# A change to a kernel

A Trainium2 kernel in Tile. Each change is traced through the code before it is run; then its result is given, and at the end why.

## The inputs

From the reference program:

~~~python
D_MODEL = 1024
BATCH = 1
SEQ = 2048
DEPTH = 1
A_HEADS = 8
A_HEAD_DIM = 64
A_WIDTH = A_HEADS * A_HEAD_DIM
DECAY_LORA = 64
ICLR_LORA = 64
DECAY_SCALE = 0.6065306597
GN_EPS = 64e-5
B_HEADS = 8
QK_NOPE_DIM = 64
QK_ROPE_DIM = 32
V_HEAD_DIM = 64
Q_LORA_RANK = 256
KV_LORA_RANK = 128
B_WIDTH = B_HEADS * V_HEAD_DIM
ROPE_THETA = 10000.0
Q_BLOCK = 128
NORM_EPS = 1e-6
N_BRANCHES = 2
SHIFT_COLS = 3 * A_WIDTH + DECAY_LORA + ICLR_LORA
IN_COLS = SHIFT_COLS + A_WIDTH + Q_LORA_RANK + KV_LORA_RANK + QK_ROPE_DIM + B_WIDTH + N_BRANCHES * D_MODEL
kernel_name = 'hybrid_rwkv7_mla_gated_block'
_drawn_inputs = setup_inputs
def setup_inputs(seed: int = 0) -> dict:
    key = jax.random.key(seed)
    ks = jax.random.split(key, 24)
    n = lambda i, shape, s=1.0: s * jax.random.normal(ks[i], shape, jnp.float32)
    x = n(0, (BATCH, SEQ, D_MODEL))
    positions = (jnp.arange(SEQ, dtype=jnp.int32)[None, :]
                 + jax.random.randint(ks[1], (BATCH, 1), 0, 1024, dtype=jnp.int32))
    return {
        'x': x,
        'positions': positions,
        'g_pre': 1.0 + n(2, (D_MODEL,), 0.05),
        'w_in': n(3, (D_MODEL, IN_COLS), D_MODEL ** -0.5),
        'b_gate': n(4, (N_BRANCHES * D_MODEL,), 0.01),
        'mu_shift': jax.random.uniform(ks[5], (SHIFT_COLS,), jnp.float32),
        'w0': n(6, (A_WIDTH,), 0.5),
        'w_decay_up': n(7, (DECAY_LORA, A_WIDTH), 0.1),
        'a0': n(8, (A_WIDTH,), 0.5),
        'w_iclr_up': n(9, (ICLR_LORA, A_WIDTH), 0.5 * ICLR_LORA ** -0.5),
        'k_k': 0.85 + n(10, (A_WIDTH,), 0.05),
        'k_a': 1.0 + n(11, (A_WIDTH,), 0.05),
        'r_k': n(12, (A_HEADS, A_HEAD_DIM), 0.1),
        'gn_gain': 1.0 + n(13, (A_WIDTH,), 0.05),
        'gn_bias': n(14, (A_WIDTH,), 0.01),
        'w_out_a': n(15, (A_WIDTH, D_MODEL), A_WIDTH ** -0.5),
        'g_q': 1.0 + n(16, (Q_LORA_RANK,), 0.05),
        'w_uq': n(17, (Q_LORA_RANK, B_HEADS * (QK_NOPE_DIM + QK_ROPE_DIM)), Q_LORA_RANK ** -0.5),
        'g_kv': 1.0 + n(18, (KV_LORA_RANK,), 0.05),
        'w_ukv': n(19, (KV_LORA_RANK, B_HEADS * (QK_NOPE_DIM + V_HEAD_DIM)), KV_LORA_RANK ** -0.5),
        'w_out_b': n(20, (B_WIDTH, D_MODEL), B_WIDTH ** -0.5),
        'w_o': n(21, (D_MODEL, D_MODEL), D_MODEL ** -0.5),
        'g_post': 1.0 + n(22, (D_MODEL,), 0.05),
    }
def setup_inputs(seed=0):
    import zlib
    import numpy as np
    out = dict(_drawn_inputs(seed))
    spreads = {}
    factors = {'b_gate': 8.0,
     'k_k': 48.352,
     'gn_bias': 64.0,
     'g_q': 8.0,
     'g_kv': 8.0,
     'w0': 3.061,
     'w_decay_up': 6.136,
     'w_iclr_up': 2.937,
     'k_a': 8.0,
     'r_k': 2.729,
     'gn_gain': 8.0}
    for name, (base, spread) in spreads.items():
        noise = np.random.default_rng([zlib.crc32(name.encode()), seed]).standard_normal(out[name].shape)
        drawn = base * np.exp(spread * noise) if base else spread * noise
        out[name] = __import__('jax').numpy.asarray(drawn.astype(out[name].dtype))
    for name, factor in factors.items():
        out[name] = (out[name] * factor).astype(out[name].dtype)
    return out
~~~

## The kernel

This version passes the check below. Parts that the changes do not touch are left out, as marked.

~~~python
import math
from contextlib import ExitStack
import concourse.bass as bass
import concourse.tile as tile
from concourse import mybir
from concourse.masks import make_identity
from concourse._compat import with_exitstack
F32 = mybir.dt.float32
F32R = mybir.dt.float32r
I32 = mybir.dt.int32
BF16 = mybir.dt.bfloat16
AF = mybir.ActivationFunctionType
ALU = mybir.AluOpType
AX = mybir.AxisListType
PSUM = bass.MemoryType.PSUM
DRAM = bass.MemoryType.DRAM
P = 128
D = 1024
KC = D // P
HD = 64
NP = 4
# ... lines 22 to 24 left out
C_FEAT, C_ZA, C_CQ, C_CKV, C_KPE, C_ZB, C_G = 0, 1664, 2176, 2432, 2560, 2592, 3104
# ... lines 26 to 33 left out
def f32(ap):
    return ap.bitcast(F32)
# ... lines 36 to 38 left out
def hybrid_layer(ctx, tc, x, positions, g_pre, w_in, b_gate, mu_shift, w0, w_decay_up, a0, w_iclr_up, k_k, k_a,
                 r_k, gn_gain, gn_bias, w_out_a, g_q, w_uq, g_kv, w_ukv, w_out_b, w_o, g_post, out):
    nc = tc.nc
    V, A, G, PE = nc.vector, nc.scalar, nc.gpsimd, nc.tensor
    T = x.shape[0]
    NS = T // 512
    NT = T // P
    cp = ctx.enter_context(tc.tile_pool(name="cp", bufs=1))
# ... lines 47 to 49 left out
    st = ExitStack()
    sb = st.enter_context(tc.tile_pool(name="p1", bufs=1, reuse_waits="tile"))
    pp = st.enter_context(tc.tile_pool(name="p1s", bufs=1, reuse_waits="tile", space=PSUM))
    pst = ExitStack()
    sa = pst.enter_context(tc.tile_pool(name="p1a", bufs=1, reuse_waits="tile"))
    ppa = pst.enter_context(tc.tile_pool(name="p1as", bufs=1, reuse_waits="tile", space=PSUM))
    est = ExitStack()
    se = est.enter_context(tc.tile_pool(name="p1e", bufs=1, reuse_waits="tile", side="right"))
    x0 = []
    for i, (pool, tag, bufs) in enumerate(((sa, "xt", 2), (sa, "xt", 2), (sb, "AR", 2), (se, "Qg", 1))):
# ... lines 60 to 73 left out
        G.affine_select(out=mask[r * HD:(r + 1) * HD, 0:HD], in_=mask[r * HD:(r + 1) * HD, 0:HD],
                        pattern=[[1, HD]], compare_op=ALU.is_gt, fill=0.0, base=0, channel_multiplier=-1)
        G.affine_select(out=mask[r * HD:(r + 1) * HD, HD:P], in_=mask[r * HD:(r + 1) * HD, HD:P],
                        pattern=[[1, HD]], compare_op=ALU.is_ge, fill=0.0, base=0, channel_multiplier=-1)
    osel = cp.tile([P, NS, HD], F32, name="osel")
# ... lines 79 to 114 left out
        G.affine_select(out=nbias, in_=nbias, pattern=[[0, 1]], compare_op=ALU.not_equal, fill=EPS, base=-r,
                        channel_multiplier=1)
# ... lines 117 to 119 left out
        G.affine_select(out=losgn[32 * r:32 * r + 32], in_=losgn[32 * r:32 * r + 32], pattern=[[0, 1]],
                        compare_op=ALU.is_ge, fill=0.0, base=-16, channel_multiplier=1)
# ... lines 122 to 150 left out
    def dtile(name, shape, dt=F32):
        return dr.tile(shape, dt, name=name)
# ... lines 153 to 155 left out
    d_kr = dtile("d_kr", [32, 2, T], F32R)
    d_ya = {(p, s): dtile(f"d_ya{p}_{s}", [P, 512]) for p in range(NP) for s in range(NS)}
    d_ob = {(p, s): dtile(f"d_ob{p}_{s}", [P, 512]) for p in range(NP) for s in range(NS)}
# ... lines 159 to 161 left out
    d_x = {(s, k): dtile(f"d_x{s}_{k}", [P, 4, 512]) for s in range(NS - 1) for k in range(4)}
    d_zg = {(s, i): dtile(f"d_zg{s}_{i}", [P, 512]) for s, n in ((NS - 1, 24), (NS - 2, 18)) for i in range(n)}
    d_lat = {(i, s): dtile(f"d_lat{i}_{s}", [P, 512]) for i in range(3) for s in range(NS)}
    def make_xT(pool, psp, ptag, pbufs, s, g_rep, Xs):
        XH, XL = Xs
        for i in range(4):
# ... lines 168 to 177 left out
            if s:
                G.tensor_scalar(ss, ss, 1.0 / D, EPS, op0=ALU.mult, op1=ALU.add)
                G.tensor_tensor(rstd, ss, mhalf[:, 0:1], op=ALU.pow)
            else:
                V.tensor_scalar(ss, ss, 1.0 / D, EPS, op0=ALU.mult, op1=ALU.add)
                A.activation(ss, ss, AF.Sqrt)
                V.reciprocal(rstd, ss)
            V.scalar_tensor_tensor(xt, xt, rstd, g_rep, op0=ALU.mult, op1=ALU.mult)
            for k in range(2):
                pt = psp.tile([P, 512], F32, name="xps", tag=ptag, bufs=pbufs)
                for c in range(4):
                    PE.transpose(pt[:, c * P:(c + 1) * P], xt[:, (4 * k + c) * P:(4 * k + c + 1) * P], ident)
                pv = pt.rearrange("p (c t) -> p c t", c=4)
                hi = XH[:, 4 * k:4 * k + 4, i * P:(i + 1) * P]
                A.copy(hi, pv)
                V.tensor_tensor(XL[:, 4 * k:4 * k + 4, i * P:(i + 1) * P], pv, f32(hi), op=ALU.subtract)
        if s < NS - 1:
            for k in range(4):
                nc.sync.dma_start(d_x[s, k], f32(Xs[k // 2][:, k % 2 * 4:k % 2 * 4 + 4, :]))
    def load_xT(Xs, s):
        for k in range(4):
            G.dma_start(Xs[k // 2][:, k % 2 * 4:k % 2 * 4 + 4, :], d_x[s, k])
# ... lines 200 to 224 stand in the diff
            t = slice(i * 512 // cut, (i + 1) * 512 // cut)
            mm3(ps[:, t], [(w[c], (XH[:, c, t], XL[:, c, t])) for c in range(KC)])
    with st:
        lora = []
        for nm, wsrc, base in (("wd", w_decay_up, 0), ("wa", w_iclr_up, 64)):
            raw = sa.tile([P, 512], F32, name="lraw", tag="fsh", bufs=2)
            for r in range(2):
                nc.sync.dma_start(raw[r * HD:(r + 1) * HD, :], wsrc)
            w1 = se.tile([P, 512], F32R, name=f"{nm}1", bufs=1)
            w2 = se.tile([P, 512], F32R, name=f"{nm}2", bufs=1)
            G.tensor_copy(w1, raw)
            G.memset(f32(w2), 0.0)
            G.tensor_tensor(w2[base:base + HD, :], raw[base:base + HD, :], f32(w1[base:base + HD, :]),
                            op=ALU.subtract)
            lora.append((w1, w2))
# ... lines 240 to 246 left out
        def shift(ps, j):
            mf = sa.tile([P, 512], F32, name="mf", tag="mf", bufs=2)
            A.mul(mf, ps, col("mu", j))
            f = sa.tile([P, 512], F32, name="fsh", tag="fsh", bufs=2)
            V.scalar_tensor_tensor(f[:, 1:512], ps[:, 1:512], dcol(OMU, j), mf[:, 0:511], op0=ALU.mult, op1=ALU.add)
# ... lines 252 to 259 stand in the diff
        def rope_tables():
            W = [P, NT, 16]
            posi = se.tile([P, NT], I32, name="posi", tag="Qg", bufs=1)
            nc.sync.dma_start(posi, positions.rearrange("(t p) -> p t", p=P), allow_slow_non_contiguous=True)
# ... lines 264 to 272 left out
            for k, step in enumerate((65536.0, 64.0)):
                pt = se.tile(W, F32, name=f"part{k}", tag="rf", bufs=2)
                m = MAGIC * step
                V.tensor_scalar(pt, rest, m, m, op0=ALU.add, op1=ALU.subtract)
                nr = se.tile(W, F32, name=f"rest{k}", tag="sqe", bufs=2)
                V.tensor_tensor(nr, rest, pt, op=ALU.subtract)
                V.tensor_scalar(pt, pt, 1.0 / step, None, op0=ALU.mult)
                parts.append((pt, step))
# ... lines 281 to 285 left out
            def reduce_turns(t):
                V.tensor_scalar(tmp2, t, MAGIC, MAGIC, op0=ALU.add, op1=ALU.subtract)
                V.tensor_tensor(t, t, tmp2, op=ALU.subtract)
            from fractions import Fraction
            inv2pi = Fraction(0.15915494309189533577) + Fraction(-9.839338337591243e-18)
            for pt, step in parts:
# ... lines 292 to 302 left out
            V.tensor_scalar(hpart, rest, MAGIC / 1024.0, MAGIC / 1024.0, op0=ALU.add, op1=ALU.subtract)
# ... lines 304 to 307 left out
            for h in (h1, h2, h3):
                V.tensor_scalar(tmp, hpart, h, None, op0=ALU.mult)
                reduce_turns(tmp)
                V.tensor_tensor(frac, frac, tmp, op=ALU.add)
            V.tensor_scalar(tmp, rest, float(inv2pi), None, op0=ALU.mult)
            V.tensor_tensor(frac, frac, tmp, op=ALU.add)
# ... lines 314 to 321 left out
            V.tensor_scalar(frac, frac, 0.25, None, op0=ALU.add)
# ... lines 323 to 331 left out
            for s in range(NS):
                pr = pp.tile([P, 512], F32, name="pr", tag="e", bufs=1)
                for i in range(4):
                    PE.transpose(pr[:, i * P:(i + 1) * P], cs[:, s * 4 + i, :], ident)
                rt = sb.tile([P, 512], F32, name="rt", tag="bs", bufs=1)
                A.copy(rt, pr)
                nc.sync.dma_start(d_rope[:, s * 512:(s + 1) * 512], rt)
        def proj_seg(s):
            make_xT(sa, ppa, "pj", 2, s, g_rep, X)
# ... lines 341 to 361 stand in the diff
                yield
# ... lines 363 to 376 stand in the diff
            rb = sa.tile([P, 512], F32, name="rb", tag="fsh", bufs=2)
            V.tensor_tensor(ra[0:32], ps[0:32, :], rt[0:32, :], op=ALU.mult)
            V.tensor_tensor(rb[0:32], ps[32:64, :], rt[32:64, :], op=ALU.mult)
            G.tensor_tensor(ra[0:32], ra[0:32], rb[0:32], op=ALU.add)
            kr = [sa.tile([P, 512], F32R, name=f"kr{k}", tag="mf", bufs=2) for k in range(2)]
            split(kr[0][0:32], kr[1][0:32], ra[0:32], G, G)
            for k in range(2):
                G.dma_start(d_kr[:, k, cols_], kr[k][0:32])
            yield
        def gates_seg():
            xs = NS - 1
            for s, i in d_zg:
                if s != xs:
                    xs = s
                    load_xT(X, s)
                ps = pj()
                c0 = (C_ZA, C_ZB, C_G, C_G + 4 * P, C_G + 8 * P, C_G + 12 * P)[i // 4] + (i % 4) * P
                proj(ps, wtile(c0), X)
                th = sa.tile([P, 512], F32, name="thg", tag="mf", bufs=2)
                if i < 8:
                    A.activation(th, ps, AF.Tanh, scale=0.5)
                    V.scalar_tensor_tensor(th, th, 1.0, ps, op0=ALU.add, op1=ALU.mult)
# ... lines 399 to 401 left out
                yield
        def uv_new():
            return sb.tile([P, 2, NP, HD], F32, name="uv", tag="uv", bufs=5)
        def elem(hs, E):
# ... lines 406 to 411 left out
            n2 = pp.tile([P, 512], F32, name="n2", tag="e", bufs=1)[:, 0:256]
            kfs = []
            for p in range(NP):
# ... lines 415 to 419 left out
                PE.matmul(n2[32 * p:32 * p + 32, :], lhsT=s_hd, rhs=sq, start=True, stop=(p >= 2),
                          skip_group_check=True)
            lats = []
            for i in range(3):
# ... lines 424 to 429 left out
                PE.matmul(n2[32 * w:32 * w + 32, :], lhsT=(s_cq, s_kv)[w], rhs=sq, start=False, stop=(i >= 1),
                          skip_group_check=True)
# ... lines 432 to 440 left out
            for i in range(3):
                f = lats[i]
                bc = pp.tile([P, 512], F32, name="bc", tag="e", bufs=1)
# ... lines 444 to 449 left out
            hl = [se.tile([P, 256], F32R, name=f"hl{k}", tag=f"hl{k}", bufs=1) for k in range(2)]
# ... lines 451 to 511 left out
        def zblock(hs, E, c):
            Z = zm(hs, c)
            for h in range(2):
# ... lines 515 to 519 left out
                for j in range(2):
                    r = slice(h * HD + 32 * j, h * HD + 32 * j + 32)
                    q0 = j * 32 + h * 16 + 4 * c
# ... lines 523 to 532 left out
        def tokmaj(hs, E):
# ... lines 534 to 545 left out
            for i in range(2):
# ... lines 547 to 549 left out
                for c2 in range(2):
                    for h in range(2):
                        dst = uvs[2 * i + c2][(1 - h) * HD:(2 - h) * HD, h, :, :]
                        src = pv[c2 * HD:(c2 + 1) * HD, :, h * HD:(h + 1) * HD]
# ... lines 554 to 558 left out
        def invert(hs, E):
# ... lines 560 to 569 left out
            X = E["X"] = Xinv[hs % 2]
# ... lines 571 to 581 left out
        def merge(hs, E):
            X = E["X"]
# ... lines 584 to 607 left out
        def chunk(hs, E, c, nu):
            Z, X, uv, pcs = zm(hs, c), E["X"], E["uv"][c], E["pcs"]
# ... lines 610 to 738 left out
        sv = vst.enter_context(tc.tile_pool(name="pv", bufs=1, reuse_waits="tile", side="right"))
        sk = kst.enter_context(tc.tile_pool(name="pk", bufs=1, reuse_waits="tile", side="right"))
        nmask2 = sv.tile([P, 2, P], F32R, name="nmask2")
        ident2 = sv.tile([P, 2, P], F32R, name="ident2")
        for k, (dst, op, fill) in enumerate(((nmask2, ALU.is_ge, -1e30), (ident2, ALU.not_equal, 1.0))):
# ... lines 744 to 750 left out
            A.copy(dst, half)
        identr = sv.tile([P, P], F32R, name="identr")
        A.copy(identr, ident)
        Vt = [sk.tile([P, NT, 3 * P], F32, name="Vt0"), sv.tile([P, NT, P], F32, name="Vt1", tag="vt1", bufs=1)]
        kvl = sk.tile([P, 2, T], F32R, name="kvl")
        for s in range(NS):
            G.dma_start(kvl[:, :, s * 512:(s + 1) * 512], d_kv[s])
        wv3 = w_ukv.rearrange("k (h n) -> k h n", n=P)
        kws, qws = {}, {}
        def attn_weights(p, pool, bufs):
            kraw = pool.tile([P, 2, HD], F32, name="kraw", tag="kraw", bufs=1)
            nc.sync.dma_start(kraw, wv3[:, 2 * p:2 * p + 2, 0:HD])
            kwh = pool.tile([P, P], F32R, name="kwh", tag="kwh", bufs=1)
            kwl = pool.tile([P, P], F32R, name="kwl", tag="kwl", bufs=1)
            split(kwh, kwl, kraw.rearrange("p h n -> p (h n)"), A, V)
            kws[p], qws[p] = (kwh, kwl), []
            hq = [w_uq[:, (2 * p + h) * 96:(2 * p + h + 1) * 96] for h in range(2)]
            for pieces in ([(HD * h, HD, hq[h][:, 0:HD]) for h in range(2)],
# ... lines 769 to 771 left out
                qws[p].append(load_w(pool, None, 2, P, bufs=bufs, tag="wq", pieces=pieces))
# ... lines 773 to 776 left out
        split(vh, vl, vraw, A, V)
        run(step(NH))
        for t in range(NT):
            ps = pp.tile([P, 512], F32, name="pv2", **(dict(tag="z", bufs=2) if t % 3 else dict(tag="e", bufs=1)))
            ts_ = slice(t * P, (t + 1) * P)
            mm3(ps, [((kvl[:, 0, ts_], kvl[:, 1, ts_]), (vh, vl))])
            A.copy(Vt[0][:, t, :], ps[:, 0:3 * P])
            V.tensor_copy(Vt[1][:, t, :], ps[:, 3 * P:512])
        run(gates_seg())
        pst.close()
        NQ = 3
        sw = kst.enter_context(tc.tile_pool(name="pw", bufs=1, reuse_waits="tile", side="right"))
# ... lines 789 to 811 stand in the diff
        def load_cq(g, pool):
            t = pool.tile([P, 2, 2, 512], F32R, name="cqt", tag="cqt", bufs=1)
            G.dma_start(t, d_cq[g])
            return t
        def load_rt(g, pool):
            t = pool.tile([P, 512], F32, name="rt", tag="rt", bufs=2)
            nc.sync.dma_start(t, d_rope[:, g * 512:(g + 1) * 512])
            return t
# ... lines 820 to 856 stand in the diff
                for c in range(g + 1):
                    w = 512 if c < g else (j + 1) * P
                    ks_ = slice(c * 512, c * 512 + w)
# ... lines 860 to 871 stand in the diff
            m1 = sb.tile([P, 2, 4], F32, name="m1", tag="m1", bufs=2)
            V.tensor_reduce(m1, mx[:, :, :, 0:g + 1], axis=AX.X, op=ALU.max)
            mh = sb.tile([P, 2, 4], F32R, name="mh", tag="mh", bufs=2)
            V.tensor_scalar(mh, m1, -1.0, None, op0=ALU.mult)
# ... lines 876 to 882 stand in the diff
        key_tiles(kp, 0)
        qst = ExitStack()
        sq = qst.enter_context(tc.tile_pool(name="pq", bufs=1, reuse_waits="tile", side="right"))
        Q0 = q_tiles(sq, "x")
        with tc.tile_pool(name="pks", bufs=1, reuse_waits="tile", space=PSUM) as ppk:
            for _ in queries(0, Q0, sq, ppk, "pk", 1, load_cq(0, sq), load_rt(0, sq)):
                pass
    first.close()
    scale = 1.0 / math.sqrt(96.0)
# ... lines 892 to 897 stand in the diff
        G.memset(bself, 0.0)
        for g in range(NS):
            for h in range(2):
                sl = bself[h * HD:(h + 1) * HD, g, h * HD:(h + 1) * HD]
                for k in (0, 32):
                    G.affine_select(out=sl, in_=sl, pattern=[[0, HD]], compare_op=ALU.not_equal, fill=1.0, base=-g - k,
                                    channel_multiplier=1)
        G.tensor_copy(bsel, bself)
# ... lines 906 to 925 stand in the diff
                diag = kb >= 4 * g
                for k, (kt, qt, n) in enumerate(((kh, QH, HD), (kh, QL, HD), (kl, QH, HD), (KR4, QR, HD),
# ... lines 928 to 998 stand in the diff
        gp_rep = sb.tile([P, D], F32, name="gp_rep")
        nc.sync.dma_start(gp_rep, g_post.rearrange("(o n) -> o n", o=1).to_broadcast([P, D]))
        def pj():
            return pp.tile([P, 512], F32, name="pj3", tag="pj", bufs=2)
        def t_(name, bufs=2):
            return sb.tile([P, 512], F32, name=name, tag=name, bufs=bufs)
# ... lines 1005 to 1010 stand in the diff
            B = []
            for br, c0, dsrc in ((0, C_ZA, d_ya), (1, C_ZB, d_ob)):
                BH = sb.tile([P, NP, 512], F32R, name=f"BH{br}", tag=f"BH{br}", bufs=1)
                BL = sb.tile([P, NP, 512], F32R, name=f"BL{br}", tag=f"BL{br}", bufs=1)
                for p in range(NP):
                    y = t_("yin")
                    nc.sync.dma_start(y, dsrc[p, s])
                    th = t_("th3")
                    if (s, 4 * br + p) in d_zg:
# ... lines 1020 to 1026 stand in the diff
                    split(BH[:, p, :], BL[:, p, :], y, A, e3)
                B.append((BH, BL))
            MH = sb.tile([P, KC, 512], F32R, name="MH", tag="MH", bufs=1)
            ML = sb.tile([P, KC, 512], F32R, name="ML", tag="ML", bufs=1)
            for m in range(KC):
                prods = []
                for br, wsrc in ((0, w_out_a), (1, w_out_b)):
                    tg = t_("tg")
                    if (s, 8 + br * KC + m) in d_zg:
                        nc.sync.dma_start(tg, d_zg[s, 8 + br * KC + m])
# ... lines 1037 to 1046 stand in the diff
                    prods.append(tg)
                G.tensor_tensor(prods[0], prods[0], prods[1], op=ALU.add)
                split(MH[:, m, :], ML[:, m, :], prods[0], A, G)
            nx = [t for t in order[si + 1:] if (t, 23) not in d_zg][:1]
            if nx and nx[0] != xs:
                xs = nx[0]
                load_xT(X, xs)
            h2 = [sb.tile([P, D], F32, name=f"h2{i}", tag=f"h2{i}", bufs=1) for i in range(4)]
            ss = sb.tile([P, 4, 2], F32, name="ss3", tag="ss3", bufs=2)
            s4 = sb.tile([P, 4], F32, name="s4", tag="s4", bufs=2)
            for n in range(2):
# ... lines 1058 to 1069 stand in the diff
                    mm3(po, [((MH[:, c, is_], ML[:, c, is_]), ws[c]) for c in range(KC)])
                    sq = pp.tile([P, 512], F32, name="sq3", tag="tr", bufs=2)
                    A.activation(sq, po, AF.Square, accum_out=ss[:, i, n:n + 1])
                    V.tensor_copy(h2[i][:, ns_], po)
# ... lines 1074 to 1076 left out
                    G.tensor_tensor(si_, ss[:, i, 0:1], ss[:, i, 1:2], op=ALU.add)
                    G.tensor_scalar(si_, si_, 1.0 / D, 4.0 * EPS, op0=ALU.mult, op1=ALU.add)
                    G.tensor_tensor(si_, si_, mhalf[:, 0:1], op=ALU.pow)
                    tt = s * 4 + i
                    for k in range(2):
                        ks_ = slice(k * 512, (k + 1) * 512)
                        hk = h2[i][:, ks_]
                        xr = ring[:, (2 * i + k) % 4, :]
                        nc.sync.dma_start(xr, x[tt * P:(tt + 1) * P, ks_])
                        V.scalar_tensor_tensor(hk, hk, si_, gp_rep[:, ks_], op0=ALU.mult, op1=ALU.mult)
                        (V if k else G).tensor_tensor(hk, hk, xr, op=ALU.add)
                        nc.sync.dma_start(out[tt * P:(tt + 1) * P, ks_], hk)
    vst.close()
_INS = ['x', 'positions', 'g_pre', 'w_in', 'b_gate', 'mu_shift', 'w0', 'w_decay_up', 'a0', 'w_iclr_up', 'k_k', 'k_a',
        'r_k', 'gn_gain', 'gn_bias', 'w_out_a', 'g_q', 'w_uq', 'g_kv', 'w_ukv', 'w_out_b', 'w_o', 'g_post']
_FLAT = {'x': (2048, 1024), 'positions': (2048,), 'r_k': (512,)}
def kernel(**inputs):
    import numpy as _np
    import concourse.bacc as _bacc
    from concourse.bass_utils import run_bass_kernel_spmd as _run
    nc = _bacc.Bacc("TRN2", target_bir_lowering=False, num_devices=1)
    arrays, args = {}, []
    for name in _INS:
# ... lines 1100 to 1103 left out
        args.append(nc.dram_tensor(f"in_{name}_dram", a.shape, mybir.dt.from_np(a.dtype), kind="ExternalInput").ap())
    args.append(nc.dram_tensor("out_0_dram", (2048, 1024), F32, kind="ExternalOutput").ap())
    with tile.TileContext(nc, schedule_with_timeline_sim=True) as tc:
        hybrid_layer(tc, *args)
    r = _run(nc, [arrays], core_ids=[0])
    return r.results[0]["out_0_dram"].reshape(1, 2048, 1024)
~~~

## The check

Each version is built for the chip and then run in the instruction-level simulator with its race detector on. The run must end, and the outputs must be finite and agree with the reference within bounds. A version can fail by a data race, a semaphore race, a deadlock, NaN or inf, wrong values, a read of memory that it has not written, or a refusal by the build. The simulator fills memory that was never written with NaN and refuses most reads of bytes that still belong to an earlier tile. Tile gives a tile its slot at its first write; tiles of one tag take their slots in the order in which the code first writes them, while other ready work may be reordered; a deadlock over slots is found when the kernel is built.

## Change 1, to the kernel above

~~~diff
--- before.py
+++ after.py
@@ -200,25 +200,34 @@
     def split(hi, lo, src, ehi, elo):
         (ehi.copy if ehi is A else ehi.tensor_copy)(hi, src)
         elo.tensor_tensor(lo, src, f32(hi), op=ALU.subtract)
-    def load_w(pool, src, nk, n, elo=None, bufs=3, tag="w", pieces=None, raws=2):
+    d_w = {}
+    def load_w(pool, src, nk, n, elo=None, bufs=3, tag="w", pieces=None, raws=2, key=None, keep=True):
         res = []
+        kept = d_w.get(key)
+        if key is not None and kept is None and keep:
+            d_w[key] = dtile(f"d_w{key}", [P, -(-nk // 4), 2, 4, n])
         for k0 in range(0, nk, 4):
             m = min(4, nk - k0)
-            raw = pool.tile([P, m, P], F32, name=f"{tag}raw", tag=f"{tag}raw", bufs=raws)
-            for lo_, n_, ap in (pieces or [(0, n, src)]):
-                nc.sync.dma_start(raw[:, :, lo_:lo_ + n_],
-                                  ap[k0 * P:(k0 + m) * P, :].rearrange("(c p) n -> p c n", p=P))
-            wh = pool.tile([P, m, P], F32R, name=f"{tag}h", tag=f"{tag}h", bufs=bufs)
-            wl = pool.tile([P, m, P], F32R, name=f"{tag}l", tag=f"{tag}l", bufs=bufs)
-            split(wh[:, :, 0:n], wl[:, :, 0:n], raw[:, :, 0:n], A, elo or G)
-            res += [(wh[:, c, 0:n], wl[:, c, 0:n]) for c in range(m)]
+            w = pool.tile([P, 2, m, P], F32R, name=f"{tag}hl", tag=f"{tag}hl", bufs=bufs)
+            wn = w if n == P else w[:, :, :, 0:n]
+            if kept is not None:
+                nc.sync.dma_start(f32(wn), kept[:, k0 // 4])
+            else:
+                raw = pool.tile([P, m, P], F32, name=f"{tag}raw", tag=f"{tag}raw", bufs=raws)
+                for lo_, n_, ap in (pieces or [(0, n, src)]):
+                    nc.sync.dma_start(raw[:, :, lo_:lo_ + n_],
+                                      ap[k0 * P:(k0 + m) * P, :].rearrange("(c p) n -> p c n", p=P))
+                split(wn[:, 0], wn[:, 1], raw[:, :, 0:n], A, elo or G)
+                if key is not None and keep:
+                    nc.sync.dma_start(d_w[key][:, k0 // 4], f32(wn))
+            res += [(w[:, 0, c, 0:n], w[:, 1, c, 0:n]) for c in range(m)]
         return res
-    def mm3(ps, pairs, stop=True):
+    def mm3(ps, pairs, stop=True, mm=PE.matmul):
         n = len(pairs)
         for i, ((lh, ll), (rh, rl)) in enumerate(pairs):
-            PE.matmul(ps, lhsT=lh, rhs=rh, start=(i == 0), stop=False)
-            PE.matmul(ps, lhsT=lh, rhs=rl, start=False, stop=False)
-            PE.matmul(ps, lhsT=ll, rhs=rh, start=False, stop=(stop and i == n - 1))
+            mm(ps, lhsT=lh, rhs=rh, start=(i == 0), stop=False)
+            mm(ps, lhsT=lh, rhs=rl, start=False, stop=False)
+            mm(ps, lhsT=ll, rhs=rh, start=False, stop=(stop and i == n - 1))
     def proj(ps, w, X, cut=1):
         XH, XL = X
         for i in range(cut):
@@ -252,8 +261,8 @@
             V.scalar_tensor_tensor(f[:, 0:1], ps[:, 0:1], dcol(OMU, j), halo[:, j:j + 1], op0=ALU.mult, op1=ALU.add)
             G.tensor_copy(halo[:, j:j + 1], mf[:, 511:512])
             return f
-        def wtile(c0, n=P, elo=None):
-            return load_w(sa, w_in[:, c0:c0 + n], KC, n, elo)
+        def wtile(c0, n=P, elo=None, keep=True):
+            return load_w(sa, w_in[:, c0:c0 + n], KC, n, elo, key=f"i{c0}", keep=keep)
         def pj():
             return ppa.tile([P, 512], F32, name="pj", tag="pj", bufs=2)
         X = [sa.tile([P, KC, 512], F32R, name=n) for n in ("xh", "xl")]
@@ -341,21 +350,23 @@
             if s == 0:
                 parameters()
             cols_ = slice(s * 512, (s + 1) * 512)
+            def later(i):
+                return bool(s or i % 2)
             ps = pj()
-            proj(ps, wtile(1536, elo=G if s else V), X, 2)
+            proj(ps, wtile(1536, elo=G if s else V, keep=later(0)), X, 2)
             f = shift(ps, 12)
             A.activation(f[0:HD, :], f[0:HD, :], AF.Tanh)
             nc.sync.dma_start(d_wa[s], f)
             yield
             for p in range(NP):
                 ps = pj()
-                proj(ps, wtile(512 + p * P), X)
+                proj(ps, wtile(512 + p * P, keep=later(p)), X)
                 f = shift(ps, 4 + p)
                 nc.sync.dma_start(d_f["k", p, s], f)
                 yield
             for i, c0 in enumerate((C_CQ, C_CQ + P, C_CKV)):
                 ps = pj()
-                proj(ps, wtile(c0), X)
+                proj(ps, wtile(c0, keep=later(i)), X)
                 f = sa.tile([P, 512], F32, name="lat", tag="fsh", bufs=2)
                 A.copy(f, ps)
                 nc.sync.dma_start(d_lat[i, s], f)
@@ -363,14 +374,14 @@
             for p in range(NP):
                 for nm, c0, j in (("r", 0, 0), ("v", 1024, 8)):
                     ps = pj()
-                    proj(ps, wtile(c0 + p * P), X)
+                    proj(ps, wtile(c0 + p * P, keep=later(j // 8)), X)
                     f = shift(ps, j + p)
                     nc.sync.dma_start(d_f[nm, p, s], f)
                     yield
             ps = pj()
             k1 = w_in[:, C_KPE:C_KPE + 32]
             proj(ps[0:HD, :], load_w(sa, None, KC, HD, pieces=[(0, 32, k1), (32, 16, k1[:, 16:32]),
-                                                               (48, 16, k1[:, 0:16])]), X)
+                                                               (48, 16, k1[:, 0:16])], key="kpe"), X)
             rt = sa.tile([P, 512], F32, name="rtab", tag="mf", bufs=2)
             nc.sync.dma_start(rt[0:HD], d_rope[32:96, cols_])
             ra = sa.tile([P, 512], F32, name="ra", tag="fsh", bufs=2)
@@ -789,23 +800,16 @@
         attn_weights(0, sw, 2)
         kp = kst.enter_context(tc.tile_pool(name="pkk", bufs=1, reuse_waits="tile", side="right"))
         KH, KL = [], []
-        KR4 = kp.tile([P, T], F32R, name="KR4")
-        KR5 = kp.tile([P, T], F32R, name="KR5")
-        for r in range(4):
-            G.dma_start(KR4[32 * r:32 * r + 32, :], d_kr[:, 0, :])
-        for h in range(2):
-            G.dma_start(KR5[HD * h:HD * h + 32, :], d_kr[:, 1, :])
-            V.memset(f32(KR5[HD * h + 32:HD * h + 33, :]), 1.0)
         def key_tiles(pool, i):
             KH.append(pool.tile([P, T], F32R, name=f"KH{i}"))
             KL.append(pool.tile([P, T], F32R, name=f"KL{i}"))
-        def keys(p, psp, ptag, pbufs):
+        def keys(p, psp, ptag, pbufs, mm):
             kwh, kwl = kws[p]
             for s in range(0, NS, 2):
                 ps = psp.tile([P, 2, 512], F32, name="pk", tag=ptag, bufs=pbufs)
                 for k in range(2):
                     ss_ = slice((s + k) * 512, (s + k + 1) * 512)
-                    mm3(ps[:, k, :], [((kwh, kwl), (kvl[:, 0, ss_], kvl[:, 1, ss_]))])
+                    mm3(ps[:, k, :], [((kwh, kwl), (kvl[:, 0, ss_], kvl[:, 1, ss_]))], mm=mm)
                 ss_ = slice(s * 512, (s + 2) * 512)
                 split(KH[p % 2][:, ss_], KL[p % 2][:, ss_], ps.rearrange("p k t -> p (k t)"), A, V)
                 yield
@@ -820,37 +824,38 @@
         def q_tiles(pool, i):
             return [pool.tile([P, 512], F32R, name=f"Q{k}{i}") for k in "HLRM"]
         HR = [slice(h * HD, (h + 1) * HD) for h in range(2)]
-        def queries(i, Q, sb, psp, ptag, pbufs, cqt=None, rt=None):
+        def queries(i, Q, sb, psp, ptag, pbufs, cqt=None, rt=None, mm=PE.matmul):
             p, g = divmod(i, NS)
             if g == 0:
                 if p:
                     attn_weights(p, sb, 2)
-                yield from keys(p, psp, ptag, pbufs)
+                yield from keys(p, psp, ptag, pbufs, mm)
             if cqt is None:
                 cqt = load_cq(g, sb)
                 rt = load_rt(g, sb)
             QH, QL, QR, QM = Q
-            kh = KH[p % 2]
             pq = psp.tile([P, 2, 512], F32, name="pq", tag=ptag, bufs=pbufs)
             for k in range(2):
                 ps = pq[:, k, :]
-                mm3(ps, [(qws[p][k][c], (cqt[:, c, 0, :], cqt[:, c, 1, :])) for c in range(2)])
+                mm3(ps, [(qws[p][k][c], (cqt[:, c, 0, :], cqt[:, c, 1, :])) for c in range(2)], mm=mm)
                 if k == 0:
                     split(QH, QL, ps, A, V)
-                    yield
             ra = sb.tile([HD, 512], F32, name="qra", tag="qra", bufs=1)
-            rb = sb.tile([HD, 512], F32, name="qrb", tag="qrb", bufs=1)
             V.tensor_tensor(ra, ps[0:HD, :], rt[0:HD, :], op=ALU.mult)
-            V.tensor_tensor(rb, ps[HD:P, :], rt[HD:P, :], op=ALU.mult)
-            G.tensor_tensor(ra, ra, rb, op=ALU.add)
+            V.tensor_tensor(ps[HD:P, :], ps[HD:P, :], rt[HD:P, :], op=ALU.mult)
+            V.tensor_tensor(ra, ra, ps[HD:P, :], op=ALU.add)
             hl = sb.tile([HD, 2, 512], F32R, name="qhl", tag="qhl", bufs=1)
-            split(hl[:, 0], hl[:, 1], ra, A, G)
+            split(hl[:, 0], hl[:, 1], ra, A, V)
             for h in range(2):
                 r = slice(32 * h, 32 * h + 32)
                 nc.sync.dma_start(f32(QR[HD * h:HD * h + 32, :]), f32(hl[r, 0]))
                 nc.sync.dma_start(f32(QR[HD * h + 32:HD * h + HD, :]), f32(hl[r, 1]))
                 nc.sync.dma_start(f32(QM[HD * h:HD * h + 32, :]), f32(hl[r, 0]))
             yield
+        def row_max(i, Q, KR4, sb, psp, ptag, pbufs, mm=PE.matmul):
+            p, g = divmod(i, NS)
+            QH, QL, QR, QM = Q
+            kh = KH[p % 2]
             mx = sb.tile([P, 2, 4, NS], F32, name="mx", tag="mx", bufs=2)
             for j in range(4):
                 js = slice(j * P, (j + 1) * P)
@@ -860,12 +865,12 @@
                     pm = psp.tile([P, 2, 512], F32, name="pm", tag=ptag, bufs=pbufs)
                     for k, (qt, kt) in enumerate(((QH, kh), (QR, KR4))):
                         for h in range(2):
-                            PE.matmul(pm[:, h, 0:w], lhsT=qt[HR[h], js], rhs=kt[HR[h], ks_], start=(k == 0),
+                            mm(pm[:, h, 0:w], lhsT=qt[HR[h], js], rhs=kt[HR[h], ks_], start=(k == 0),
                                       stop=(k == 1 and c < g))
                     if c == g:
                         for a in range(2):
                             for h in range(2):
-                                PE.matmul(pm[:, h, w - P:w], lhsT=nmask2[HR[h], a, :], rhs=ident2[HR[h], a, :],
+                                mm(pm[:, h, w - P:w], lhsT=nmask2[HR[h], a, :], rhs=ident2[HR[h], a, :],
                                           start=False, stop=(a == 1))
                     V.tensor_reduce(mx[:, :, j, c], pm[:, :, 0:w], axis=AX.X, op=ALU.max)
                     yield
@@ -876,7 +881,7 @@
             pn = psp.tile([P, 2, 512], F32, name="pn", tag=ptag, bufs=pbufs)
             for h in range(2):
                 for j in range(4):
-                    PE.matmul(pn[0:1, h, j * P:(j + 1) * P], lhsT=mh[:, h, j:j + 1], rhs=identr, start=True, stop=True)
+                    mm(pn[0:1, h, j * P:(j + 1) * P], lhsT=mh[:, h, j:j + 1], rhs=identr, start=True, stop=True)
             for h in range(2):
                 A.copy(QM[HD * h + 32:HD * h + 33, :], pn[0:1, h, :])
             yield
@@ -892,6 +897,13 @@
     with ExitStack() as st:
         sb = st.enter_context(tc.tile_pool(name="p2", bufs=1, reuse_waits="tile"))
         pp = st.enter_context(tc.tile_pool(name="p2s", bufs=1, reuse_waits="tile", space=PSUM))
+        KR4 = sb.tile([P, T], F32R, name="KR4")
+        KR5 = sb.tile([P, T], F32R, name="KR5")
+        for r in range(4):
+            G.dma_start(KR4[32 * r:32 * r + 32, :], d_kr[:, 0, :])
+        for h in range(2):
+            G.dma_start(KR5[HD * h:HD * h + 32, :], d_kr[:, 1, :])
+            V.memset(f32(KR5[HD * h + 32:HD * h + 33, :]), 1.0)
         Q = [q_tiles(sb, i) for i in range(NQ)]
         bsel = sb.tile([P, NS, P], F32R, name="bsel")
         bself = sb.tile([P, NS, P], F32, name="bself", tag="pt", bufs=4)
@@ -906,20 +918,22 @@
         rsgn = sb.tile([P, 1], F32, name="rsgn")
         for k in range(4):
             G.memset(rsgn[32 * k:32 * k + 32], -1.0 * (k % 2))
-        pair = {}
-        def attend(i):
+        pair, late, after = {}, [], []
+        def mm(*args, **kw):
+            tc.keep_in_program_order(PE.matmul(*args, **kw))
+        def flush(n):
+            while len(late) > n:
+                late.pop(0)()
+        def follow():
+            if after:
+                after.pop(0)()
+        def attend(i, slot):
             p, g = divmod(i, NS)
             QH, QL, QR, QM = Q[i % NQ] if i else Q0
             kh, kl = KH[p % 2], KL[p % 2]
-            if g == 0:
-                pair["sum"] = pp.tile([P, 512], F32, name="psum_s", tag="sum", bufs=1)
-                pair["O"] = sb.tile([P, NS, 512], F32, name="Ou", tag="Ou", bufs=1)
-            psum_s, Ou = pair["sum"], pair["O"]
-            po = pp.tile([P, 512], F32, name="po", tag="po", bufs=1)
-            acc = None
             nk = 4 * g + 4
-            late = []
-            for kb in range(nk):
+            cur = {}
+            def scores(kb):
                 q0 = max(0, kb - 4 * g) * P
                 ks_ = slice(kb * P, (kb + 1) * P)
                 pst = pp.tile([P, 2, 512], F32, name="pst", tag="st", bufs=2)
@@ -928,71 +942,117 @@
                                                  (KR5, QM, 33))):
                     for h in range(2):
                         r = slice(h * HD, h * HD + n)
-                        PE.matmul(pst[:, h, q0:512], lhsT=kt[r, ks_], rhs=qt[r, q0:512], start=(k == 0),
-                                  stop=(k == 4 and not diag))
+                        mm(pst[:, h, q0:512], lhsT=kt[r, ks_], rhs=qt[r, q0:512], start=(k == 0),
+                           stop=(k == 4 and not diag))
                 if diag:
                     for a in range(2):
                         for h in range(2):
-                            PE.matmul(pst[:, h, q0:q0 + P], lhsT=ident2[HR[h], a, :], rhs=nmask2[HR[h], a, :],
-                                      start=False, stop=(a == 1))
+                            mm(pst[:, h, q0:q0 + P], lhsT=ident2[HR[h], a, :], rhs=nmask2[HR[h], a, :],
+                               start=False, stop=(a == 1))
                 if kb == 0:
-                    pt = sb.tile([P, 2, 512], F32, name="acc", tag="acc", bufs=2)
-                    acc = pt
+                    pt = cur["acc"] = sb.tile([P, 2, 512], F32, name="acc", tag="acc", bufs=2)
                 else:
                     pt = sb.tile([P, 2, 512], F32, name="pt", tag="pt", bufs=4)
                 A.activation(pt[:, :, q0:512], pst[:, :, q0:512], AF.Exp, scale=scale)
-                def values_in(kb=kb, q0=q0, pt=pt):
+                def values_in():
+                    if kb == 0:
+                        cur["po"] = pp.tile([P, 512], F32, name="po", tag="po", bufs=1)
+                    po = cur["po"]
                     for h in range(2):
-                        PE.matmul(po[h * HD:(h + 1) * HD, q0:512],
-                                  lhsT=Vt[p // 3][:, kb, (2 * p % 6 + h) * HD:(2 * p % 6 + h + 1) * HD],
-                                  rhs=pt[:, h, q0:512], start=(kb == 0), stop=(kb == nk - 1))
+                        mm(po[h * HD:(h + 1) * HD, q0:512],
+                           lhsT=Vt[p // 3][:, kb, (2 * p % 6 + h) * HD:(2 * p % 6 + h + 1) * HD],
+                           rhs=pt[:, h, q0:512], start=(kb == 0), stop=(kb == nk - 1))
                     if kb:
-                        e = V if kb % 2 else G
-                        e.tensor_tensor(acc[:, :, q0:512], acc[:, :, q0:512], pt[:, :, q0:512], op=ALU.add)
+                        acc = cur["acc"]
+                        G.tensor_tensor(acc[:, :, q0:512], acc[:, :, q0:512], pt[:, :, q0:512], op=ALU.add)
+                    if kb == nk - 1:
+                        ou = sb.tile([P, 512], F32, name="Ou", tag=f"Ou{g}", bufs=1 if g else 2)
+                        A.copy(ou, po)
+                        pair[p, g] = ou
+                        after.append(total)
                 late.append(values_in)
-                if len(late) > 2:
-                    late.pop(0)()
-                    late.pop(0)()
-                yield
-            while late:
-                late.pop(0)()
-            for h in range(2):
-                PE.matmul(psum_s[h * HD:(h + 1) * HD, :], lhsT=osel[:, g, :], rhs=acc[:, h], start=(g == 0),
-                          stop=(g == NS - 1), skip_group_check=True)
-            A.copy(Ou[:, g, :], po)
-            yield
-            if g == NS - 1:
-                rec = sb.tile([P, 2, 512], F32, name="rec", tag="pt", bufs=4)[:, 0]
-                V.reciprocal(rec, psum_s)
-                rhl = sb.tile([P, 2, 512], F32R, name="rhl", tag="pt", bufs=4)
-                A.copy(rhl[:, 0], rec)
-                V.scalar_tensor_tensor(rhl[:, 1], f32(rhl[:, 0]), rsgn, rec, op0=ALU.mult, op1=ALU.add)
-                for g_ in range(0, NS, 2):
-                    bc = pp.tile([P, 2, 512], F32, name="bc2", tag="mx", bufs=1)
-                    for k in range(2):
-                        PE.matmul(bc[:, k, :], lhsT=bsel[:, g_ + k, :], rhs=rhl[:, 1], start=True, stop=True)
-                    V.tensor_tensor(Ou[:, g_:g_ + 2, :], Ou[:, g_:g_ + 2, :], bc, op=ALU.mult)
-                    for k in range(2):
-                        nc.sync.dma_start(d_ob[p, g_ + k], Ou[:, g_ + k, :])
-                    yield
+            def total():
+                if g == 0:
+                    pair["sum"] = pp.tile([P, 512], F32, name="psum_s", tag="sum", bufs=1)
+                ps = pair["sum"]
+                for h in range(2):
+                    mm(ps[h * HD:(h + 1) * HD, :], lhsT=osel[:, g, :], rhs=cur["acc"][:, h], start=(g == 0),
+                       stop=(g == NS - 1), skip_group_check=True)
+                if g == NS - 1:
+                    rec = kp2.tile([P, 512], F32, name="rec", tag="rec", bufs=1)
+                    for k in range(4):
+                        V.reciprocal(rec[:, k * P:(k + 1) * P], ps[:, k * P:(k + 1) * P])
+                    rech = kp2.tile([P, 512], F32R, name="rech", tag="rech", bufs=1)
+                    A.copy(rech, rec)
+                    rhl = kp2.tile([P, 512], F32R, name="rhl", tag="rhl", bufs=1)
+                    V.scalar_tensor_tensor(rhl, f32(rech), rsgn, rec, op0=ALU.mult, op1=ALU.add)
+                    after.extend([lambda: None, lambda: norm(0, rhl), lambda: norm(2, rhl)])
+            def norm(g_, rhl):
+                bc = pp.tile([P, 2, 512], F32, name="bc2", tag="mx", bufs=1)
+                for k in range(2):
+                    mm(bc[:, k, :], lhsT=bsel[:, g_ + k, :], rhs=rhl, start=True, stop=True)
+                for k in range(2):
+                    ou = pair.pop((p, g_ + k))
+                    V.tensor_tensor(ou, ou, bc[:, k, :], op=ALU.mult)
+                    nc.sync.dma_start(d_ob[p, g_ + k], ou)
+            for kb in range(0, nk, 2):
+                slot(0)
+                scores(kb)
+                slot(1)
+                scores(kb + 1)
+                slot(0)
+                todo = bool(after)
+                flush(2)
+                if todo:
+                    follow()
         NG = NP * NS
-        nq = 1
+        steps, due = [], [0]
+        for i in range(1, NG):
+            g = i % NS
+            prep = [(queries(i, Q[i % NQ], sb, pp, "mx", 1, mm=mm), max(0, i - NQ + 1))] * (1 if g else 3)
+            at_ = max(0, len(steps) - 3)
+            steps[at_:at_] = prep
+            due[-1] = len(steps)
+            steps += [(row_max(i, Q[i % NQ], KR4, sb, pp, "mx", 1, mm=mm), 0)] * (4 * g + 5)
+            due.append(len(steps))
+        done, kbs, gone = 0, 0, 0
+        def step_():
+            nonlocal done
+            gen, need = steps[done]
+            if need > gone:
+                return False
+            next(gen, None)
+            done += 1
+            return True
+        def slot(spare):
+            nonlocal kbs
+            if not spare:
+                kbs += 1
+            if done + spare < min(len(steps), 24 + (len(steps) - 24) * kbs // (10 * NG)):
+                step_()
+        for _ in row_max(0, Q0, KR4, sb, pp, "mx", 1, mm=mm):
+            pass
         for i in range(NG):
-            if i == NG - NS:
+            while done < due[i] and step_():
+                pass
+            assert done >= due[i], (i, done, due)
+            attend(i, slot)
+            gone = i + 1
+            if i == 0:
+                qst.close()
+                kp2 = st.enter_context(tc.tile_pool(name="p2k", bufs=1, reuse_waits="tile"))
+                key_tiles(kp2, 1)
+            if i == NG - NS - 1:
+                while done < due[NG - NS]:
+                    step_()
+                flush(0)
                 kst.close()
                 sx = vst.enter_context(tc.tile_pool(name="px", bufs=1, reuse_waits="tile", side="right"))
                 X = [sx.tile([P, KC, 512], F32R, name=n) for n in ("xh3", "xl3")]
                 load_xT(X, 0)
-            while nq < min(i + NQ, NG):
-                for _ in queries(nq, Q[nq % NQ], sb, pp, "mx", 1):
-                    pass
-                nq += 1
-            for _ in attend(i):
-                pass
-            if i == 0:
-                qst.close()
-                kp = st.enter_context(tc.tile_pool(name="p2k", bufs=1, reuse_waits="tile"))
-                key_tiles(kp, 1)
+        flush(0)
+        while after:
+            follow()
     with ExitStack() as st:
         sb = st.enter_context(tc.tile_pool(name="p3", bufs=1, reuse_waits="tile"))
         pp = st.enter_context(tc.tile_pool(name="p3s", bufs=1, reuse_waits="tile", space=PSUM))
@@ -1005,6 +1065,7 @@
         ring = sv.tile([P, 4, 512], F32, name="ring", tag="vt1", bufs=1)
         order = [0, 3, 1, 2]
         xs = 0
+        d_wf = {}
         for si, s in enumerate(order):
             stored = (s, 23) in d_zg
             e3 = V if stored else G
@@ -1020,7 +1081,8 @@
                         nc.sync.dma_start(th, d_zg[s, 4 * br + p])
                     else:
                         ps = pj()
-                        proj(ps, load_w(sx, w_in[:, c0 + p * P:c0 + (p + 1) * P], KC, P, elo=V, raws=4, bufs=4), X)
+                        proj(ps, load_w(sx, w_in[:, c0 + p * P:c0 + (p + 1) * P], KC, P, elo=V, bufs=5,
+                                        key=f"i{c0 + p * P}"), X)
                         A.activation(th, ps, AF.Tanh, scale=0.5)
                         V.scalar_tensor_tensor(th, th, 1.0, ps, op0=ALU.add, op1=ALU.mult)
                     V.scalar_tensor_tensor(y, th, 0.5, y, op0=ALU.mult, op1=ALU.mult)
@@ -1037,10 +1099,10 @@
                     else:
                         ps = pj()
                         c0 = C_G + br * D + m * P
-                        proj(ps, load_w(sx, w_in[:, c0:c0 + P], KC, P, elo=V, raws=4, bufs=4), X)
+                        proj(ps, load_w(sx, w_in[:, c0:c0 + P], KC, P, elo=V, bufs=5, key=f"i{c0}"), X)
                         A.activation(tg, ps, AF.Tanh, scale=0.5, bias=dcol(HBG, br * KC + m))
                     po = pp.tile([P, 512], F32, name="py", tag="py", bufs=4)
-                    wo = load_w(sx, wsrc[:, m * P:(m + 1) * P], NP, P, elo=e3, raws=4, bufs=4)
+                    wo = load_w(sx, wsrc[:, m * P:(m + 1) * P], NP, P, elo=e3, bufs=5, key=f"o{br}_{m}")
                     BH, BL = B[br]
                     mm3(po, [(wo[c], (BH[:, c, :], BL[:, c, :])) for c in range(NP)])
                     V.scalar_tensor_tensor(tg, tg, 1.0, po, op0=ALU.add, op1=ALU.mult)
@@ -1058,12 +1120,16 @@
                 ns_ = slice(n * 512, (n + 1) * 512)
                 ws = []
                 for c in range(KC):
-                    raw = sb.tile([P, 512], F32, name="wfr", tag="wfr", bufs=2)
-                    nc.sync.dma_start(raw, w_o[c * P:(c + 1) * P, ns_])
-                    wh = sb.tile([P, 512], F32R, name="wfh", tag="wfh", bufs=8)
-                    wl = sb.tile([P, 512], F32R, name="wfl", tag="wfl", bufs=8)
-                    split(wh, wl, raw, A, V)
-                    ws.append((wh, wl))
+                    wf = sb.tile([P, 2, 512], F32R, name="wf", tag="wf", bufs=8)
+                    if (n, c) in d_wf:
+                        nc.sync.dma_start(f32(wf), d_wf[n, c])
+                    else:
+                        d_wf[n, c] = dtile(f"d_wf{n}_{c}", [P, 2, 512])
+                        raw = sb.tile([P, 512], F32, name="wfr", tag="wfr", bufs=2)
+                        nc.sync.dma_start(raw, w_o[c * P:(c + 1) * P, ns_])
+                        split(wf[:, 0], wf[:, 1], raw, A, V)
+                        nc.sync.dma_start(d_wf[n, c], f32(wf))
+                    ws.append((wf[:, 0], wf[:, 1]))
                 for i in range(4):
                     po = pp.tile([P, 512], F32, name="pout", tag="py", bufs=4)
                     is_ = slice(i * P, (i + 1) * P)
~~~

### Trace

1. Hunks in order.
 - `load_w`: one tile `{tag}hl` of `[P, 2, m, P]` replaces the h and l tiles; DRAM cache `d_w` by key.
 - `mm3`: takes `mm`.
 - `wtile`/`proj_seg`: keys `i{c0}`, `keep=later(..)`, key `kpe`.
 - `KR4`/`KR5` move from `kp` (right) to p2's `sb`.
 - `queries` loses its row-max half and `rb`, and writes into PSUM `ps[HD:P]`; `row_max` is a new generator.
 - `attend` becomes `scores`/`values_in`/`total`/`norm` with the queues `late` and `after`; `Ou` is split per g; `rec`, `rech`, `rhl` live in `kp2`.
 - A schedule `steps`/`due`; `kst` closes after i = 11.
 - Phase 3: cached weights, `wf` tile, `d_wf`.

2. `load_w` cache: is anything read before it is written, or under a wrong key? `kept` is taken before `d_w[key]` is registered, so the first call with `keep` splits and stores both halves `[:, 0]` and `[:, 1]`. Trip s=0, column 1536: `later(0)` is False, so nothing is registered; s=1 splits again and stores; s=2 loads. Column 640 (p=1) stores at s=0. Keys are start columns: 0..384, 512..896, 1024..1408, 1536, 1664.., 2176, 2304, 2432, 2592.., 3104..; no two different widths share one, and `kpe` is separate. Calls with key None (`attn_weights`) get None from `d_w.get(None)` and skip both stores.

3. Shapes: for `kpe`, n = 64, `wn` is `[P,2,4,64]`, and `kept[:, k0//4]` of `[P,2,2,4,64]` gives `[P,2,4,64]`. For `o{br}_{m}`, nk = 4 gives `[P,1,2,4,128]`. Equal. Is a sync DMA into an F32R tile a cast, which the Trainium skill ties to GpSimd? Both sides are F32 through `f32(wn)`, so there is no cast, and the stored bits were already rounded by `split`. `dma_start(f32(QR...), f32(hl...))` has the same form for a matmul operand.

4. Phase 3 keys: `gates_seg` runs `wtile(c0)` with keep True for i = 0..23 at s=3: four columns from C_ZA, four from C_ZB, sixteen from C_G. Phase 3 asks for `C_ZA + p*P`, `C_ZB + p*P`, `C_G + br*D + m*P`: the same 24. `d_wf[n,c]` and `o{br}_{m}` are stored in the first segment (s=0) and loaded later.
 Bytes: w 3×4K against 3×2K+3×2K; phase 3 5×4K+2×2K = 24K against 4×2K×3 = 24K; wf 8×4K as before. No growth.

5. Moved `KR4`/`KR5`: does p2's space grow? At the `pq` peak, left gains 16K, and `Ou` goes from 8K to 10K, while `qrb` leaves sb (−2K); right loses 16K of `kp` and 2K of `qrb` in `pq`. Net −2K. After `qst.close()` `kp2` has 6K more than before, but `pq` held about 26K (Q0 8, cqt 8, rt 4, qra 2, qhl 4) against `kp2`'s 16+6 = 22K. The peak is therefore no higher than the passing one.
 First reads: row_max(0) reads KR4 after its `G.dma_start` lines; queries no longer read it. Closed.

6. PSUM in p2: sum 1 + po 1 + st 2×2 + mx 2 = 8 banks. Is an mx tile held across a yield? `pq` is now read completely before the only yield that follows it; the keys tile is split before its yield; `pm` is reduced, `pn` copied and `bc` consumed, each within one step. One slot suffices.

7. `V.tensor_tensor(ps[HD:P, :], ps[HD:P, :], rt[HD:P, :])`: one PSUM input and an fp32 PSUM output, which the Trainium skill's PSUM page allows for VectorE. Next, `ra, ra, ps[HD:P]`: ra starts at partition 0, ps at 64. Is that the forbidden quadrant pair? The skill's Vector page concerns two SBUF inputs; here one is PSUM, so it is not an A and the back-end comparison does not apply. `A.copy` for QH reads bank 0 of `pq` while V writes bank 1. Closed.

8. Generator counts. `queries` with g=0: keys yields for s=0 and 2, then one more, 3 = `(1 if g else 3)`. Else 1. `row_max`: Σ over j of g+1 is 4(g+1), plus one = 4g+5. Both match.
 `due`: i=1 puts one prep at 0, due[0]=1, then 9 row-max steps, due=[1,10]; i=2 inserts at 7, due[1]=11, then 13 steps, giving 24. So due[i] includes prep(i+1), with need i−1 ≤ gone=i: the assertion holds. The two `slot(0)` calls per two blocks give 160 kbs in all = 10×16.

9. Q buffers: queries(j) needs gone ≥ j−2, so attend(j−3), the former user of Q[j%3], has been emitted. In the middle, queries(4) (keys of pair 1 into KH[1]) needs gone ≥ 2; `key_tiles(kp2, 1)` ran when i = 0 ended. Keys of pair 2 overwrite KH[0] with need 6, after attend(3). QM row 32 is written in row_max's last step, which due[i] includes.

10. `late`/`pt`: at kb=4 `late` holds 2 and 3, and pt4, pt5 are allocated: 4 live of 4; `flush(2)` then frees 2 and 3. Acc has two slots: is total(i) always emitted before acc(i+2)? i=3: total(3) runs in attend(4) at kb=2 and extends `after` with a blank, norm(0), norm(2). Attend(5): kb=0 flush appends total(4), follow takes the blank; kb=2 norm(0); kb=4 norm(2); kb=6 total(4). Acc(6) comes afterwards. It closes with no trip to spare. In attend(6) kb=0, `todo` is False; total(5) runs at kb=2.

11. `Ou`: ou(4), tag Ou0, is written in attend(5) kb=0, before norm(0) of pair 0 at kb=2, hence two bufs. ou(5), tag Ou1, is written in attend(6), after both norms. `rhl` has one slot, and its norms run long before the next total with g=3. `psum_s` of pair 1 starts in total(4), after total(3)'s reciprocals. `po` is first written at kb=0 inside `values_in`, after the previous copy in queue order. So the forced PE order meets no slot whose release comes later in the code.

12. Accumulation: `psum_s` halves h=0 and h=1 lie on different quadrants, start only at g=0, so no clear hits the other. `rhl` = rech·rsgn + rec gives the full value in even quadrants and the remainder in odd ones, as before; bsel selects rows g and g+32.

13. `kst.close()` after i=11: are kvl, Vt[0] or KH[0] still needed? When `while done < due[NG - NS]` ends, keys(3) and row_max(12) have been emitted, and need 11 for queries(13) ≤ gone = 12 cannot stop the loop; `flush(0)` emits the last Vt[0] reads (pair 2, p//3=0). Pair 3 uses KH[1], Vt[1] in sv, nmask2 and identr in sv, and wq in sb. Total(11) needs acc (sb), osel (cp) and kp2. Closed. After i=15, `flush(0)` and the `after` loop emit total(15) and both norms before phase 3 reads `d_ob`.

14. `tc.keep_in_program_order` is a builder method whose body is not printed; nothing printed contradicts its use. The declaration of `dr` is left out too, but existing DRAM tiles come from the same pool.

15. Weighing: no fault was found. The riskiest access is the acc slot across attend(4) to attend(6), closed by `follow()` at kb=6 of attend(5). What remains is the unseen ordering method and the scheduler. The forecast is that the version passes.

Verdict before the run: it passes the check (chance of passing: 82 in 100).

### Result

The version passed the check.

## Why change 1 passed

A near version read memory that it had not written, or went out of bounds:

~~~text
RuntimeError: Attempt to read data for sbuf tensor QM0_11863 (id: 1496) accessed memory that's potentially conflicting with
  - Xinv1_433 (line 251, id: 35)
~~~

From that version to this one:

~~~diff
--- before.py
+++ after.py
@@ -1011,6 +1011,7 @@
             g = i % NS
             prep = [(queries(i, Q[i % NQ], sb, pp, "mx", 1, mm=mm), max(0, i - NQ + 1))] * (1 if g else 3)
-            at_ = len(steps) - 3 if i > 1 else 0
+            at_ = max(0, len(steps) - 3)
             steps[at_:at_] = prep
+            due[-1] = len(steps)
             steps += [(row_max(i, Q[i % NQ], KR4, sb, pp, "mx", 1, mm=mm), 0)] * (4 * g + 5)
             due.append(len(steps))
~~~

The riskiest place is rows 32 and 96 of each `QM` tile (row 32 of each half), which hold the negated row maximum. `scores` reads it through `(KR5, QM, 33)`; the last step of `row_max` writes it with `A.copy(QM[HD * h + 32:HD * h + 33, :], pn[0:1, h, :])`. `while done < due[i]` must therefore cover that step. Inserting the next `prep` before the last three entries pushes them back, and `due[-1] = len(steps)` restores the count.

In the near version `due[3]` stays 42, while `row_max(3)` occupies entries 25 to 38 and 42 to 44, since three preps for query 4 go in at 39. By hand count, `attend(2)` starts at 24 and its 18 slots reach 42, so nothing is caught up. The first `slot(0)` of `attend(3)` runs entry 42, and `scores(0)` then reads `QM0` before entry 44 writes row 32. Those bytes still conflict with `Xinv1`, as the message says. Queries 1 and 2 escaped because only one entry was missing, and the first `slot(0)` supplied it.

Here `due[3]` is 45. The deciding rule is the code's emission order plus the checker's refusal of an earlier tile's bytes. The changed `at_` line yields the same values in both versions.

The trace in hindsight. Steps 8 and 9 decided it: step 8 recounted `due` after the first two insertions (1, then 11; its 24 is the entry before the third insertion raises it to 25), and step 9 tied "QM row 32 is written in row_max's last step" to `due[i]`. That is exactly what the near version lacked. Step 15 ranked the `acc` slot as riskier, a matter of choice that the near run does not support. Step 14 rested on left-out lines: the body of `tc.keep_in_program_order` and the pool `dr`. The pass settles in the simulator that neither stops this version, and that the `acc` rotation builds; it shows nothing about the chip.

To carry over. When a hand-built schedule inserts work ahead of entries already counted in a deadline, recount the deadline and check that it still covers the step that last writes each operand the consumer reads.
